# A change to a kernel

A Trainium2 kernel in raw Bass. Each change is traced through the code before it is run; then its result is given, and at the end why.

## The inputs

From the reference program:

~~~python
D_MODEL = 2048
BATCH = 1
SEQ = 1024
DEPTH = 1
DEC_BATCH = 1
DEC_SEQ = 64
PAST_LEN = 256
CHUNK = 64
E_POOL = 1024
N_POOL_GROUPS = 4
POOL_GROUP = E_POOL // N_POOL_GROUPS
POOL_WINDOWS = (2, 4, 8, 16)
POOL_BUF = max(POOL_WINDOWS) - 1
E_CONV = 1024
CONV_WIDTH = 3
CONV_BUF = CONV_WIDTH - 1
SPLIT_SIZES = (E_POOL, E_POOL, E_CONV, E_CONV, E_CONV, E_CONV, D_MODEL, D_MODEL)
IN_COLS = sum(SPLIT_SIZES)
SPLIT_IDX = tuple(int(i) for i in np.cumsum(SPLIT_SIZES)[:-1])
EPS = 1e-6
kernel_name = 'hybrid_pool_shortconv_gated_stream_step'
_drawn_inputs = setup_inputs
def setup_inputs(seed: int = 0) -> dict:
    key = jax.random.key(seed)
    ks = jax.random.split(key, 14)
    f32 = jnp.float32
    return {
        'x_prompt': jax.random.normal(ks[0], (BATCH, SEQ, D_MODEL), f32),
        'x_sample': jax.random.normal(ks[1], (DEC_BATCH, DEC_SEQ, D_MODEL), f32),
        'state_pool': jax.random.normal(ks[2], (DEPTH, DEC_BATCH, POOL_BUF, E_POOL), f32),
        'state_conv': jax.random.normal(ks[3], (DEPTH, DEC_BATCH, CONV_BUF, E_CONV), f32),
        'norm_g': 1.0 + 0.02 * jax.random.normal(ks[4], (DEPTH, D_MODEL), f32),
        'w_in': jax.random.normal(ks[5], (DEPTH, D_MODEL, IN_COLS), f32) * D_MODEL ** -0.5,
        'b_gate': 0.02 * jax.random.normal(ks[6], (DEPTH, 2 * D_MODEL), f32),
        'w_pool_mix': jax.random.normal(ks[7], (DEPTH, N_POOL_GROUPS, POOL_GROUP, POOL_GROUP), f32) * POOL_GROUP ** -0.5,
        'pool_scale': 1.0 + 0.02 * jax.random.normal(ks[8], (DEPTH, E_POOL), f32),
        'w_conv': jax.random.normal(ks[9], (DEPTH, CONV_WIDTH, E_CONV), f32) * CONV_WIDTH ** -0.5,
        'w_proj_pool': jax.random.normal(ks[10], (DEPTH, E_POOL, D_MODEL), f32) * E_POOL ** -0.5,
        'w_proj_conv': jax.random.normal(ks[11], (DEPTH, E_CONV, D_MODEL), f32) * E_CONV ** -0.5,
        'w_out': jax.random.normal(ks[12], (DEPTH, D_MODEL, D_MODEL), f32) * D_MODEL ** -0.5,
        'final_norm_g': 1.0 + 0.02 * jax.random.normal(ks[13], (D_MODEL,), f32),
    }
def setup_inputs(seed=0):
    import zlib
    import numpy as np
    out = dict(_drawn_inputs(seed))
    spreads = {}
    factors = {}
    for name, (base, spread) in spreads.items():
        noise = np.random.default_rng([zlib.crc32(name.encode()), seed]).standard_normal(out[name].shape)
        drawn = base * np.exp(spread * noise) if base else spread * noise
        out[name] = __import__('jax').numpy.asarray(drawn.astype(out[name].dtype))
    for name, factor in factors.items():
        out[name] = (out[name] * factor).astype(out[name].dtype)
    return out
~~~

## The kernel

This version passes the check below. Parts that the changes do not touch are left out, as marked.

~~~python
from contextlib import ExitStack
import concourse.bass as bass
from concourse import mybir
F32 = mybir.dt.float32
F32R = mybir.dt.float32r
ALU = mybir.AluOpType
ACT = mybir.ActivationFunctionType
P = 128
EPS = 1e-6
WINDOWS = (2, 4, 8, 16)
def bass_hybrid_stream_step(nc, x_prompt, x_sample, state_pool, state_conv, norm_g, w_in, b_gate,
                            w_pool_mix, pool_scale, w_conv, w_proj_pool, w_proj_conv, w_out,
                            final_norm_g, y_prompt, y_sample, new_pool_prompt, new_conv_prompt,
                            new_pool_sample, new_conv_sample):
    _, SEQ, D = x_prompt.shape
    DEC = x_sample.shape[1]
# ... lines 17 to 21 left out
    HALO = POOL_BUF + CONV_BUF
    TOK = SEQ + DEC
    TH = TOK // 2
    HC = TH // 2
# ... lines 26 to 28 left out
    KQ = 4
    NG = E // GROUP
    R = 4
# ... lines 32 to 36 left out
    NQ = 7
# ... lines 38 to 40 left out
    ORDER, KIND = [], []
# ... lines 42 to 51 left out
    H0, H1, YA, YB, M0, M1 = range(6)
    SIZES = (NIN, NIN, NOUT, NOUT)
    FIRST = [sum(SIZES[:ph]) for ph in range(5)]
# ... lines 55 to 58 left out
        return max(ph for ph in range(4) if FIRST[ph] <= g)
    def is_partial(g):
        return phase(g) == H1
    NC = 2
    SLOT0 = NC * NQ - 4 * NC
    CLASSIC = ((0, 0), (1, 0), (2, 1), (3, 1), (0, 2), (1, 2), (2, 3), (3, 3))
    COUPLED = [FIRST[ph + 1] - 2 for ph in (H0, H1, YA, YB)]
    TURN = ((0, 0), (0, 1), (0, 2), (1, 0), (0, 3), (1, 1), (0, 4), (1, 2), (0, 5), (1, 3), (0, 6), (1, 4), (1, 5),
            (1, 6))
    TURN0 = ((0, 1), (0, 0), (1, 0), (0, 2), *TURN[4:])
    STARTS = (FIRST[YA], FIRST[YB])
    START_TURN = (*((0, q) for q in range(NQ - 1)), (1, 0), (0, NQ - 1), *((1, q) for q in range(1, NQ)))
    assert all(a % 2 == 0 for a in COUPLED)
    QUAD0 = 6
    QUADS = range(QUAD0, COUPLED[H0], 2)
# ... lines 74 to 79 stand in the diff
    for g in range(NC, NP):
        if g - 1 in COUPLED or g - 1 in QUADS:
            continue
        if g - 1 in STARTS:
# ... lines 84 to 90 stand in the diff
    NS = n_slots
    SLOT = {e: s for s, e in AT_SLOT.items()}
    def in_quad(g):
# ... lines 94 to 99 stand in the diff
        if s >= NC * NQ:
            return 8 * NC + s - NC * NQ + 1
        g, i = divmod(s - SLOT0, 4)
        return 8 * g + 4 + i + 1
    def split_of_slot(n):
# ... lines 105 to 114 stand in the diff
        RAW_BEFORE[2 * a + 4] = 2 * a
        RAW_BEFORE[2 * a + 5] = 2 * a + 2
        RAW_BEFORE[2 * a + 6] = 2 * a + 1
    RAW_BEFORE[2 * QUAD0 + 3] = 2 * QUAD0 - 1
# ... lines 119 to 126 stand in the diff
    RAW_X, RAW_Y = 3, 4
    RAW_TILE, RAW_COUNT = {}, {}
# ... lines 129 to 134 left out
    ACT_Q = (0, 1, 2, 6)
    act_count, dve_count = {}, {}
    na = nd = 0
    for s in range(SLOT0, NS):
        g, q = pair_of(s)
        by_act = g < NC or not is_partial(g) and q in ACT_Q
        by_dve = not by_act
# ... lines 142 to 147 stand in the diff
        if by_act:
            na += 1
            act_count[s] = na
    def ring(g):
        ph = phase(g)
        if ph in (H0, H1):
# ... lines 154 to 156 left out
        ph = phase(g)
# ... lines 158 to 162 left out
        ph, j = phase(g), position(g)
# ... lines 164 to 169 left out
    with ExitStack() as ctx:
        def sem(name):
            return ctx.enter_context(nc.semaphore(name))
        def tile(name, shape, dt=F32):
            return ctx.enter_context(nc.sbuf_tensor(name, [P, *shape], dt))
        OPS_B = NQ * KQ * 2 * TH * 4
        PB_B = 2 * TOK * 4
# ... lines 177 to 179 left out
        DS_B = 2 * 2 * HC * 4
        XE0 = OPS_B
        PB0 = XE0 + XE_B
        WS0 = PB0 + 3 * PB_B
# ... lines 184 to 193 left out
        def at(name, offset, shape, dt=F32):
            n = 4
            for k in shape:
                n *= k
            assert offset + n <= ARENA, name
            return nc.alloc_sbuf_tensor_at(name, [P, *shape], dt, offset=base + offset)
        ops = at("ops", 0, [NQ, KQ, 2, TH], F32R)
# ... lines 201 to 213 left out
        ma = [at(f"ma{c}", DS0 + c * TOK * 4, [TOK]) for c in range(2)]
        so = at("so", DS0, [E])
        tb_in = at("tb_in", XE0, [4, TH])
# ... lines 217 to 224 stand in the diff
        xn = [at(f"xn{t}", place * OP_B + t0 * D * 4, [D])
              for t, (place, t0) in enumerate(((0, 0), (0, 1), (5, 0), (5, 1), (6, 0), (3, 0), (3, 1), (1, 0), (1, 1)))]
        h1raw = at("h1raw", 2 * OP_B, [3, KQ, TOK])
# ... lines 228 to 239 left out
        hi = at("hi", HI0, [R, KQ * P], F32R)
        lo = at("lo", LO0, [R, KQ * P], F32R)
        sb = at("sb", SB0, [3, KQ * P])
# ... lines 243 to 281 left out
        gates = nc.dram_tensor("gates", (4 * NG, P, 2, TOK), F32, kind="Internal").ap()
        part_a = nc.dram_tensor("part_a", (NOUT, P, 2, TOK), F32, kind="Internal").ap()
# ... lines 284 to 291 stand in the diff
        def in_couple(g):
            return g in COUPLED or g - 1 in COUPLED
        def bank(s):
# ... lines 295 to 300 stand in the diff
                other = third = 2 + g % 2
            if g - 1 in STARTS:
                chain = 3
            k = third if q in (1, 3) else other if q == 5 else chain
# ... lines 305 to 311 stand in the diff
        def target(s):
            g, q = pair_of(s)
            c, th = TARGET[q]
            if g < NC:
                g, i = divmod(s - SLOT0, 4)
                th, c = divmod(i, 2)
            return out_tile(g)[:, c, th * TH:(th + 1) * TH].rearrange("p (b n) -> p b n", n=HC)
        def quad_target(s):
# ... lines 320 to 333 stand in the diff
            yield 0, k * HC + POOL_BUF, n
            if n < HC:
# ... lines 336 to 338 left out
        def f32(a):
            return a.bitcast(F32)
# ... lines 341 to 358 left out
        first_hi = sem("first_hi")
# ... lines 360 to 367 stand in the diff
        b01_landed = sem("b01_landed")
        raw_landed = [sem(f"raw_landed{k}") for k in range(5)]
        s_made = sem("s_made")
        w_hi = sem("w_hi")
        w_lo = sem("w_lo")
        product_done = sem("product_done")
        act_drained = sem("act_drained")
        dve_drained = sem("dve_drained")
# ... lines 376 to 454 left out
            return raw_tile(m).rearrange("p (kt c) -> p kt c", c=2 * P)
# ... lines 456 to 471 stand in the diff
            if q >= NQ:
                return True, sums_of(g, q), quad_sum(g, q)
# ... lines 474 to 483 left out
        SCALED_IN_TURN = tuple(t for t in SQUARE_TURN if t in (2, 3))
        SCALED_ACT = (5, 8, 6)
        SCALED_DVE = (0, 1, 4, 7)
        COPIED_ACT = ((6, 1), (8, 1),)
# ... lines 488 to 494 stand in the diff
            return y_prompt[0, t * P:(t + 1) * P, :] if t < SEQ // P else y_sample[0]
# ... lines 496 to 510 left out
        for ph in (H1, YA, YB):
# ... lines 512 to 523 left out
            for c in range(2):
                MERGED_AT[both[c]] = (g, c)
# ... lines 526 to 540 stand in the diff
        T2_OFF = ((11, 13, 14, 15, 18, 20, 21, 22, 25, 26, 27, 28), (21, 21, 22, 22, 23, 23, 24, 25, 28, 29, 30, 32))
        T2_AT_SLOT = {}
# ... lines 543 to 548 stand in the diff
        REST_AFTER = {(0, 3): 0, (4, 3): 2, (5, 3): 1, (6, 0): 3}
        REST_TILE = (3, 0, 3, 1)
# ... lines 551 to 565 left out
        USES = 8
# ... lines 567 to 628 left out
        FIRST_SUMS = ((T1, B12, B11), (T2, B22, T1), (T3, B22, B12), (T4, B21, T2))
# ... lines 630 to 648 left out
        def wait_product_drained(eng, s):
            if s in act_count:
                eng.wait_ge(act_drained, act_count[s])
            if s in dve_count:
                eng.wait_ge(dve_drained, dve_count[s])
# ... lines 654 to 669 left out
        def _(sp):
            def load_weights(m):
                if m >= 2 * NP:
                    return
# ... lines 674 to 686 stand in the diff
                    if g < NC:
# ... lines 688 to 693 stand in the diff
                        else:
                            sp.wait_ge(w_lo, split_of_slot(SLOT[g - 1, L6]))
                            sp.wait_ge(s_made, sums_of(g, 3))
# ... lines 697 to 702 stand in the diff
                kind, i = (KIND[j - 3], (j - 3 - CONV0) // 4) if j >= 3 else (None, 0)
                if j < 3:
                    sp.wait_ge(pb_stored[ring(g)], stored_after[g - 4])
                elif kind == "xa":
                    sp.wait_ge(dve_drained, dve_count[SLOT[before, 6]])
# ... lines 708 to 711 left out
                else:
                    sp.wait_ge(pb_stored[ring(g)], stored_after[before])
# ... lines 714 to 716 left out
            def load_operand(ph, o):
                if o == 0:
# ... lines 719 to 721 left out
                    for i in range(KQ):
# ... lines 723 to 728 stand in the diff
                    if ph == YB and o == 0:
# ... lines 730 to 733 left out
                else:
                    sp.wait_ge(product_done, done_of(SLOT[FIRST[ph] - 1, o]))
# ... lines 736 to 812 left out
            for s in range(NC * NQ, NS):
# ... lines 814 to 817 left out
                if s in QUAD_LOADS:
                    for m in QUAD_LOADS[s]:
# ... lines 820 to 829 stand in the diff
                        sp.dma_start(f32(b01(c)), kept_b[c]).then_inc(b01_landed, 16)
                if q == 0 and r is None and not in_quad(g):
# ... lines 832 to 933 left out
        def _(pool):
# ... lines 935 to 979 left out
            def store_blocks(g, ph, kt):
# ... lines 981 to 983 left out
                store_sums([(p, k) for _, p, k in SUMS].index((ph, kt)))
                pool.dma_start(opq[ph][:, 2:4, kt, :], own[:, 1, 0:2 * n].rearrange("p (b n) -> p b n", n=n)) \
# ... lines 986 to 992 stand in the diff
                    wait_product_drained(pool, SLOT0 + 4 * g + 3)
                for q in range(3, NQ) if g >= NC else ():
                    wait_product_drained(pool, SLOT[g, q])
            def store_pair(g):
# ... lines 997 to 999 left out
                if ph == H0:
                    whole_pair(g)
                    pool.dma_start(part[j], out_tile(g)[:, :, :].rearrange("p c t -> p (c t)")).then_inc(pb_stored[k], 16)
# ... lines 1003 to 1041 left out
            for s in range(NC * NQ, NS):
# ... lines 1043 to 1056 left out
                    store_pair(g - 1)
                if s - 1 in SUMS_AT and ph == H0:
# ... lines 1059 to 1067 stand in the diff
            pool.wait_ge(product_done, done_of(NS - 1))
            wait_x_split(pool, YB)
# ... lines 1070 to 1086 left out
        def _(pe):
# ... lines 1088 to 1116 left out
            def first_product(g, i):
# ... lines 1118 to 1131 left out
                terms(i % 2, (SLOT0 + 4 * g + n) % R, ops[:, place], 4 * g + n + 1, (first_hi, first_lo, f + 2),
                      i in (0, 1, 4, 5))
# ... lines 1134 to 1141 stand in the diff
                if (a, q) == (QUAD0, L6):
                    pe.wait_ge(t4_landed, 32)
                b = bank(s)
                for w, half in ((hi, 0), (hi, 1), (lo, 0)):
                    if w is lo:
                        pe.wait_ge(w_lo, split_of_slot(s))
                    elif half == 0:
                        pe.wait_ge(w_hi, split_of_slot(s))
# ... lines 1150 to 1168 stand in the diff
                    return
                after_couple = g - 2 in COUPLED
# ... lines 1171 to 1300 left out
            def turn_states():
# ... lines 1302 to 1304 left out
                for k in range(KE):
                    mm = nc.tensor.transpose(flat[3][0:2 * HALO, k * P:(k + 1) * P], tails[:, k, :], ident[:, :])
# ... lines 1307 to 1321 left out
            for s in range(NC * NQ, NS):
                g, q = AT_SLOT[s]
                ph, j = phase(g), g - FIRST[phase(g)]
                if ph == H1 and j < CONV0 and j % 4 == 3 and q >= 3:
# ... lines 1326 to 1332 stand in the diff
            for p, q, t in EVENTS:
                if q < NQ:
# ... lines 1335 to 1338 left out
        def _(act):
            def split_hi(n):
# ... lines 1341 to 1343 left out
                if n >= SLOT0 + R:
                    act.wait_ge(product_done, done_of(n - R))
                if is_sum:
                    act.wait_ge(s_made, k)
                else:
                    act.wait_ge(raw_landed[RAW_TILE[k]], 16 * RAW_COUNT[k])
                nc.scalar.activation(split_of(hi, n), src, ACT.Copy).then_inc(w_hi, 1)
            def quad_drain(s):
                g, q = AT_SLOT[s]
                a = first_of(g)
                if (g, q) in ((a, 0), (a, L1)):
# ... lines 1355 to 1360 stand in the diff
                    dst, src = quad_target(s)[:, 1, :], psum(s)[:, 1, :]
                elif (g, q) == (a + 1, 0):
# ... lines 1363 to 1365 left out
                nc.scalar.copy(dst, src).then_inc(act_drained, 1)
            def t2_round(c, k):
                for i in (2,) if k == 7 else (0, 1, 2):
                    act.wait_ge(t2_made[c], 7 if k == 7 else 9)
                    nc.scalar.copy(t2[c][i][:, :, 0, :], t2_raw[c][i][:, :, 1, :]).then_inc(t2_hi[c], 1)
# ... lines 1371 to 1722 left out
        def _(dve):
# ... lines 1724 to 1729 left out
            def quad_weight_sum(a, q):
                if q == L1:
                    dve.wait_ge(raw_landed[RAW_TILE[2 * a + 3]], 16 * RAW_COUNT[2 * a + 3])
                    one, other, op = quad_block(a, 1, 0), quad_block(a, 1, 1), ALU.add
                elif q == L2:
                    dve.wait_ge(s_made, sums_of(a, L1))
                    one, other, op = quad_sum(a, L1), quad_block(a, 0, 0), ALU.subtract
                elif q == L3:
                    dve.wait_ge(s_made, sums_of(a, L2))
                    one, other, op = quad_block(a, 0, 1), quad_sum(a, L2), ALU.subtract
# ... lines 1740 to 1753 stand in the diff
                m = 2 * g
# ... lines 1755 to 1758 left out
                elif q == 2:
                    dve.wait_ge(s_made, sums_of(g, 1))
                    a, b, op = sb_of(g, 1), raw_block(g, 0, 0), ALU.subtract
                elif q == 3:
                    dve.wait_ge(s_made, sums_of(g, 2))
                    a, b, op = raw_block(g, 0, 1), sb_of(g, 2), ALU.subtract
# ... lines 1765 to 1770 stand in the diff
                b = a + 1
                after_act = {(a, 3): (a, 2), (a, 4): (a, L2), (a, L0): (a, 0), (a, L2): (a, 0), (a, L3): (a, L2),
                             (a, L4): (a, L1), (a, L5): (a, L0), (b, 0): (a, L1), (a, L6): (b, 0), (b, 3): (b, 2),
                             (b, 4): (b, 2)}[g, q]
                after_dve = {(a, 4): (a, L3), (a, L3): (a, L2), (a, L5): (a, 4), (b, 0): (a, L4), (b, 4): (a, L4)}
                dve.wait_ge(act_drained, act_count[SLOT[after_act]])
                if (g, q) in after_dve:
                    dve.wait_ge(dve_drained, dve_count[SLOT[after_dve[g, q]]])
                dve.wait_ge(product_done, done_of(s))
# ... lines 1780 to 1787 left out
                each = nc.vector.tensor_tensor(own, own, src, ALU.add)
                if q == 4:
                    own = out_tile(g)[:, 1, 0:TH].rearrange("p (b n) -> p b n", n=HC)
                    each = nc.vector.tensor_tensor(own, own, psum(s), ALU.add)
                each.then_inc(dve_drained, 1)
            def t2_step(c, k):
# ... lines 1794 to 1797 left out
                    return f32(block[:, :, 0, :]), f32(block[:, :, 1, :])
# ... lines 1799 to 1804 stand in the diff
                if k in (2, 4, 6, 7, 8):
                    dve.wait_ge(t2_made[c], k)
                if k == 7:
                    dve.wait_ge(t2_hi[c], 1)
                if k == 8:
                    dve.wait_ge(t2_kept, 16 * c + 16)
                if k >= 9:
                    dve.wait_ge(t2_hi[c], k - 7)
# ... lines 1813 to 1816 left out
                if k == 2:
                    dst, one, other, op = t1, spare_a, t1, ALU.subtract
                if k == 3:
                    dst, (one, other), op = spare_b, whole(b_block(c, 1, 1)), ALU.add
                if k == 4:
                    dst, one, other, op = t_2, spare_b, t1, ALU.subtract
                if k == 5:
                    dst, (one, other), op = t3, whole(b_block(c, 1, 0)), ALU.add
                if k == 6:
                    dst, one, other, op = t3, t3, t_2, ALU.subtract
                if k == 8:
                    dst, one, other, op = t3, spare_b, spare_a, ALU.subtract
                if k == 7 or k >= 9:
                    i = 2 if k == 7 else k - 9
                    dst, one, other, op = t2[c][i][:, :, 1, :], t2_raw[c][i][:, :, 1, :], f32(t2[c][i][:, :, 0, :]), \
                        ALU.subtract
                nc.vector.tensor_tensor(dst, one, other, op).then_inc(t2_made[c], 1)
# ... lines 1834 to 1839 stand in the diff
                    return
                c, th = TARGET[q]
                if is_partial(g):
                    if q == 0 and is_kept(g - 1):
                        dve.wait_ge(act_drained, act_count[SLOT[g - 1, 6]])
                        dve.wait_ge(dve_drained, dve_count[SLOT[g - 1, 5]])
# ... lines 1846 to 1852 left out
                if phase(g) == H1 and KIND[g - FIRST[H1]] == "xa" and q >= 3:
                    b = bank(s)
                    src = pb[ring(g)]
                    for k, b0, n in ((0, 0, HC), (1, 0, HC)) if th == 0 else \
# ... lines 1857 to 1859 left out
                        each = nc.vector.tensor_tensor(xe[:, c, e0:e0 + n], ps[b][:, k, b0:b0 + n],
# ... lines 1861 to 2359 left out
def kernel(**inputs):
# ... lines 2361 to 2366 left out
    for name in _INS:
        a = _np.ascontiguousarray(inputs[name])
        arrays[f"in_{name}_dram"] = a
        args.append(nc.dram_tensor(f"in_{name}_dram", a.shape, _mybir.dt.from_np(a.dtype), kind="ExternalInput").ap())
# ... lines 2371 to 2375 left out
    for i, shape in enumerate(outs):
        args.append(nc.dram_tensor(f"out_{i}_dram", tuple(shape), _mybir.dt.float32, kind="ExternalOutput").ap())
# ... lines 2378 to 2380 left out
~~~

## The check

Each version is built for the chip and then run in the instruction-level simulator with its race detector on. The run must end, and the outputs must be finite and agree with the reference within bounds. A version can fail by a data race, a semaphore race, a deadlock, NaN or inf, wrong values, a read of memory that it has not written, or a refusal by the build. The simulator fills memory that was never written with NaN and refuses most reads of bytes that still belong to an earlier tile.

## Change 1, to the kernel above

~~~diff
--- before.py
+++ after.py
@@ -74,6 +74,15 @@
     L0, L1, L2, L3, L4, L5, L6 = range(NQ, 2 * NQ)
     QUAD_TURN = ((0, 0), (0, L0), (0, 1), (0, L1), (0, 2), (0, L2), (0, 3), (0, L3), (0, 4), (0, L4), (0, L5), (1, 0),
                  (0, L6), (1, 1), (1, 2), (1, 3), (1, 4))
+    Q0, Q1, Q2, Q3, Q4, Q5, Q6 = range(2 * NQ, 3 * NQ)
+    LINK_TURN = ((0, 0), (0, L1), (0, 1), (0, L0), (0, 2), (0, Q0), (0, Q1), (0, L2), (0, 4), (0, L3), (0, Q2), (0, Q3),
+                 (1, 0), (0, Q4), (0, Q5), (0, L5), (1, 2), (0, L4), (0, Q6), (1, 1), (0, L6), (1, 4))
+    FIRST_LINK_TURN = ((0, 0), (0, L1), (0, 1), (0, L0), (0, 2), (0, 3), (0, L2), (0, 4), (0, L3), (1, 0), (0, L5),
+                       (1, 2), (0, L4), (1, 1), (0, L6), (1, 4))
+    LAST_LINK_TURN = (*LINK_TURN, (1, 3))
+    LINKS = QUADS[2:]
+    QUAD_TURNS = {a: QUAD_TURN if a == QUAD0 else FIRST_LINK_TURN if a == QUAD0 + 2 else
+                  LAST_LINK_TURN if a == QUADS[-1] else LINK_TURN for a in QUADS}
     assert (COUPLED[H0] - QUAD0) % 2 == 0
     AT_SLOT, BASE = {}, {}
     n_slots = NC * NQ
@@ -84,7 +93,7 @@
             BASE[g] = BASE[g - 1] + NQ
             continue
         BASE[g] = n_slots
-        for b, q in QUAD_TURN if g in QUADS else TURN0 if g == COUPLED[H0] else TURN if g in COUPLED else \
+        for b, q in QUAD_TURNS[g] if g in QUADS else TURN0 if g == COUPLED[H0] else TURN if g in COUPLED else \
                 START_TURN if g in STARTS else ((0, q) for q in range(NQ)):
             AT_SLOT[n_slots] = (g + b, q)
             n_slots += 1
@@ -94,6 +103,10 @@
         return QUAD0 <= g < COUPLED[H0]
     def first_of(g):
         return g - (g - QUAD0) % 2
+    def in_late_quad(g):
+        return in_quad(g) and first_of(g) > QUAD0
+    def is_linked(g):
+        return LINKS[0] - 1 <= g <= LINKS[-1]
     def pair_of(s):
         return AT_SLOT[s] if s in AT_SLOT else divmod(s, NQ)
     def done_of(s):
@@ -105,10 +118,26 @@
         return n - SLOT0 + 1
     def sums_of(g, q):
         return SUM_COUNT[g, q]
-    SUM_COUNT = {}
+    LATER_SUMS = {}
+    for a in QUADS[1:]:
+        s0 = BASE[a]
+        if a in LINKS:
+            LATER_SUMS |= {s0 + 4: [(a, 3)], s0 + 14: [(a + 1, 1)], s0 + 16: [(a + 1, 3)], s0 + 18: [(a + 1, 4)]}
+        else:
+            LATER_SUMS |= {s0 + 10: [(a + 1, 1)], s0 + 11: [(a + 1, 3)], s0 + 13: [(a + 1, 4)]}
+    MOVED_SUMS = {e for own in LATER_SUMS.values() for e in own}
+    def has_own_sum(n):
+        return AT_SLOT[n][1] % NQ in (1, 2, 3, 4) and AT_SLOT[n] not in MOVED_SUMS
+    SUM_COUNT, SUM_HOME = {}, {}
     for s in range(NC * NQ, NS):
-        if AT_SLOT[s][1] % NQ in (1, 2, 3, 4):
-            SUM_COUNT[AT_SLOT[s]] = len(SUM_COUNT) + 1
+        for e in ([AT_SLOT[s]] if has_own_sum(s) else []) + LATER_SUMS.get(s, []):
+            SUM_HOME[e] = len(SUM_COUNT) % 3
+            SUM_COUNT[e] = len(SUM_COUNT) + 1
+    for a in QUADS[1:]:
+        SUM_HOME |= {(a, 1): 0, (a, 2): 2, (a, 4): 2, (a + 1, 1): 0, (a + 1, 2): 2, (a + 1, 4): 2, (a + 1, 3): 3,
+                     (a, 3): 4 if a in LINKS else 0, (a, L1): 1, (a, L2): 1, (a, L3): 1, (a, L4): 1}
+        if a in LINKS:
+            SUM_HOME |= {(a, Q1): 0, (a, Q2): 0, (a, Q3): 2, (a, Q4): 0}
     RAW_BEFORE = {m: m - 3 for m in range(3, 2 * NP)}
     for a in COUPLED:
         del RAW_BEFORE[2 * a + 3]
@@ -119,8 +148,8 @@
     for a in QUADS:
         RAW_BEFORE[2 * a + 2] = 2 * a
         RAW_BEFORE[2 * a + 4] = 2 * a + 1
-        RAW_BEFORE[2 * a + 5] = 2 * a + 3
-        RAW_BEFORE[2 * a + (7 if a + 2 in QUADS else 6)] = 2 * a + 2
+        RAW_BEFORE[2 * a + 5] = 2 * a + (2 if a == QUAD0 else 3)
+        RAW_BEFORE[2 * a + (7 if a + 2 in QUADS else 6)] = 2 * a + (3 if a == QUAD0 else 2)
     COUPLE_H1 = 2 * COUPLED[H0] + 1
     del RAW_BEFORE[COUPLE_H1]
     RAW_BEFORE[COUPLE_H1 + 5] = COUPLE_H1 - 2
@@ -142,6 +171,11 @@
         if in_quad(g):
             by_act = q in (0, 1, 2, L0, L1, L2, L6)
             by_dve = q in (3, 4, L0, L2, L3, L4, L5, L6) or (g, q) == (first_of(g) + 1, 0)
+        if in_late_quad(g):
+            second = g == first_of(g)
+            by_act = q in (0, 1, L0, L1, L2, L6) or q == 2 and not (second and is_linked(g))
+            by_dve = q in (3, 4) or q >= NQ and q != L1 or \
+                q == 2 and second and is_linked(g) or not second and (q == 0 or q == 1 and is_linked(g))
         if by_dve:
             nd += 1
             dve_count[s] = nd
@@ -217,8 +251,10 @@
         ts = {ph: at(f"ts{ph}", WS0, [4, TH if ph < M0 else AH]) for ph in (H1, YA, YB, M0, M1)}
         waiting = {ph: {o: at(f"waiting{ph}_{o}", WS0, [KQ, TH]) for o in (0, 6)} for ph in (H1, YA, YB)}
         T2_AT = ((DS0, DS0 + DS_B, WS0), (WS0 + DS_B, XE0, XE0 + DS_B))
-        t2 = [[at(f"t2_{c}{i}", o, [2, 2, HC], F32R) for i, o in enumerate(T2_AT[c])] for c in (0, 1)]
-        t2_raw = [[at(f"t2_raw{c}{i}", o, [2, 2, HC]) for i, o in enumerate(T2_AT[c])] for c in (0, 1)]
+        t2 = [[at(f"t2_{c}{i}", o, [2, 2, HC], F32R) for i, o in enumerate(T2_AT[c % 2])] for c in (0, 1, 2)]
+        t2_raw = [[at(f"t2_raw{c}{i}", o, [2, 2, HC]) for i, o in enumerate(T2_AT[c % 2])] for c in (0, 1, 2)]
+        ta = at("ta", XE0, [2, 2, 2, HC], F32R)
+        s3 = at("s3", WS0 + DS_B, [2, KQ * P])
         raw_y = at("raw_y", DS0, [2 * KQ * P])
         raw_x = {ph: at(f"raw_x{ph}", XE0, [2 * KQ * P]) for ph in (H0, H1, YA, YB)}
         OP_B = KQ * 2 * TH * 4
@@ -284,8 +320,9 @@
         opq = {ph: nc.dram_tensor(f"opq{ph}", (P, 8, KQ, TH if ph < M0 else AH), F32, kind="Internal").ap()
                for ph in (H1, YA, YB, M0, M1)}
         raw_b = nc.dram_tensor("raw_b", (P, KD, DEC), F32, kind="Internal").ap()
-        kept_b = nc.dram_tensor("kept_b", (2, P, 2, 2, HC), F32, kind="Internal").ap()
-        kept_t = nc.dram_tensor("kept_t", (2, P, 2, 2, HC), F32, kind="Internal").ap()
+        kept_b = nc.dram_tensor("kept_b", (3, P, 2, 2, HC), F32, kind="Internal").ap()
+        kept_t = nc.dram_tensor("kept_t", (3, P, 2, 2, HC), F32, kind="Internal").ap()
+        kept_p = nc.dram_tensor("kept_p", (3, P, 2, 2, 2, HC), F32, kind="Internal").ap()
         low = nc.dram_tensor("low", (2, NQ, P, KQ, AH), F32, kind="Internal").ap()
         ps = [ctx.enter_context(nc.psum_tensor(f"ps{b}", [P, 2, 512], F32)) for b in range(4)]
         flat = [b[:, :, :].rearrange("p b n -> p (b n)") for b in ps]
@@ -295,6 +332,10 @@
             g, q = pair_of(s)
             if in_quad(g):
                 x = (first_of(g) - QUAD0) // 2 % 2
+                if q >= 2 * NQ:
+                    return 2
+                if in_late_quad(g) and g != first_of(g) and q in (1, 3):
+                    return 1 - x
                 return {0: x, 2: x, 4: x, 1: 2, 3: 2, L0: 3, L2: 3, L4: 3, L6: 3, L1: 1 - x, L3: 1 - x, L5: 1 - x}[q]
             chain, other, third = g % 2, 1 - g % 2, 2
             if in_couple(g):
@@ -305,7 +346,12 @@
             if g < NC:
                 k = (s - SLOT0) % 2
             return k
+        def link_half(q):
+            return 1 if q in (Q1, Q3, Q5) else 0
         def psum(s):
+            q = pair_of(s)[1]
+            if q >= 2 * NQ:
+                return ps[2][:, link_half(q), 0:HC]
             return ps[bank(s)][:, :, 0:HC]
         def out_tile(g):
             return pb_first if g == 0 else pb_second if g == 1 else pb[ring(g)]
@@ -320,14 +366,23 @@
             a, q = AT_SLOT[s]
             b, half = TARGET[q - NQ]
             return out_tile(a + b)[:, :, half * HC:(half + 1) * HC]
+        def link_target(s):
+            a, q = AT_SLOT[s]
+            own = out_tile(a if q in (Q1, Q4, Q6) else a - 1)
+            half = TH + (0 if q in (Q0, Q5, Q6) else HC)
+            return own[:, 0, half:half + HC]
+        def bank_halves(s):
+            q = pair_of(s)[1]
+            return [(2, link_half(q))] if q >= 2 * NQ else [(bank(s), 0), (bank(s), 1)]
         BANK_BEFORE, last_on = {}, {}
         for s in range(NC * NQ, SLOT[COUPLED[H0] + 1, 6] + 1):
-            BANK_BEFORE[s] = last_on[bank(s)] if bank(s) in last_on else None
-            last_on[bank(s)] = s
+            BANK_BEFORE[s] = sorted({last_on[k] for k in bank_halves(s) if k in last_on})
+            last_on |= {k: s for k in bank_halves(s)}
+        SPLIT_OPS = (5, 6, 3)
         def b01(c):
-            return ops[:, 5 + c, 0:2, :, HC:TH]
+            return ops[:, SPLIT_OPS[c], 0:2, :, HC:TH]
         def b_block(c, j, k):
-            return ops[:, 5 + c, 2 * j:2 * j + 2, :, k * HC:(k + 1) * HC]
+            return ops[:, SPLIT_OPS[c], 2 * j:2 * j + 2, :, k * HC:(k + 1) * HC]
         V_B, V_S, V_W = 0, 2 * KD, 2 * KD + KE
         def quarter(k):
             n = min(HC, SEQ - k * HC)
@@ -360,8 +415,12 @@
         first_lo = sem("first_lo")
         h1_stored = sem("h1_stored")
         t_made = sem("t_made")
-        t2_made = [sem(f"t2_made{c}") for c in range(2)]
-        t2_hi = [sem(f"t2_hi{c}") for c in range(2)]
+        t2_made = [sem(f"t2_made{c}") for c in range(3)]
+        t2_hi = [sem(f"t2_hi{c}") for c in range(3)]
+        pieces_stored = sem("pieces_stored")
+        ta_landed = sem("ta_landed")
+        t4_third_landed = sem("t4_third_landed")
+        b01_third_landed = sem("b01_third_landed")
         t2_kept = sem("t2_kept")
         b01_kept = sem("b01_kept")
         t4_landed = sem("t4_landed")
@@ -456,16 +515,27 @@
         def raw_block(g, c, h):
             return raw_pair(2 * g + h)[:, :, c * P:(c + 1) * P]
         def sb_of(g, q):
-            return sb[:, (sums_of(g, q) - 1) % 3, :].rearrange("p (kt c) -> p kt c", c=P)
+            home = SUM_HOME[g, q]
+            own = s3[:, home - 3, :] if home >= 3 else sb[:, home, :]
+            return own.rearrange("p (kt c) -> p kt c", c=P)
+        def link_block(g, j):
+            return sb_of(g, 3)[:, 2 * j:2 * j + 2, :]
+        def link_sum(a, q):
+            return sb[:, SUM_HOME[a, q], 0:2 * P].rearrange("p (kt c) -> p kt c", c=P)
         def quad_block(a, b, j):
             return raw_pair(2 * (a + b) + 1)[:, 2 * j:2 * j + 2, :]
         def quad_sum(a, q):
-            return sb[:, (sums_of(a, q) - 1) % 3, :].rearrange("p (kt c) -> p kt c", c=2 * P)
+            return sb[:, SUM_HOME[a, q], :].rearrange("p (kt c) -> p kt c", c=2 * P)
         def prep_source(n):
             g, q = pair_of(n)
             if g < NC:
                 m, c = divmod(n - SLOT0, 2)
                 return False, m, raw_block(m // 2, c, m % 2)
+            if q in (Q0, Q5, Q6):
+                own, j = {Q0: (g - 1, 0), Q5: (g - 1, 1), Q6: (g, 1)}[q]
+                return True, sums_of(own, 3), link_block(own, j)
+            if q >= 2 * NQ:
+                return True, sums_of(g, q), link_sum(g, q)
             if q in (L0, L5, L6):
                 b, j = {L0: (0, 0), L5: (0, 1), L6: (1, 1)}[q]
                 return False, 2 * (g + b) + 1, quad_block(g, b, j)
@@ -488,7 +558,10 @@
         def all_turned(tiles, a):
             return max(TURNED[t, a] for t in tiles)
         def split_of(t, n):
-            return t[:, n % R, :].rearrange("p (kt c) -> p kt c", c=2 * P if n in AT_SLOT and AT_SLOT[n][1] >= NQ else P)
+            q = AT_SLOT[n][1] if n in AT_SLOT else 0
+            if q >= 2 * NQ:
+                return t[:, n % R, 0:2 * P].rearrange("p (kt c) -> p kt c", c=P)
+            return t[:, n % R, :].rearrange("p (kt c) -> p kt c", c=2 * P if q >= NQ else P)
         def x_rows(t):
             return x_prompt[0, t * P:(t + 1) * P, :] if t < SEQ // P else x_sample[0]
         def y_rows(t):
@@ -526,15 +599,24 @@
         INPUT_DONE = {SLOT[g, 6] + 1: g - FIRST[H1] for g in range(FIRST[H1], FIRST[YA])}
         STORED_AT = {SLOT[g, 6] + 1: g for g in range(NC, NP - 2) if not in_quad(g)}
         for a in QUADS:
-            STORED_AT[SLOT[a, L5] + 2] = a
-            STORED_AT[SLOT[a + 1, 4] + 1] = a + 1
+            STORED_AT[SLOT[a, Q6 if a in LINKS else L5] + 2] = a
+            if a + 2 in LINKS:
+                STORED_AT[SLOT[a + 2, Q5] + 2] = a + 1
+            else:
+                STORED_AT[SLOT[a + 1, 4 if a == QUAD0 else 3] + 1] = a + 1
         del STORED_AT[BASE[FIRST[YB]]]
         STORED_AT[BASE[FIRST[YB]] + 2] = FIRST[YB] - 1
         QUAD_LOADS = {BASE[QUAD0 - 1] + 4: (2 * QUAD0 + 3,)}
         for a in QUADS:
-            last = a + 2 not in QUADS
-            for k, m in (((1, 2 * a + 2), (4, 2 * a + 5), (6, 2 * a + 4), (7, 2 * a + 7), (11, 2 * a + 6)) if last else
-                         ((1, 2 * a + 2), (6, 2 * a + 4), (9, 2 * a + 5), (11, 2 * a + 7))):
+            if a == QUAD0:
+                at_slots = ((1, 2 * a + 2), (6, 2 * a + 4), (9, 2 * a + 7), (11, 2 * a + 5))
+            elif a not in LINKS:
+                at_slots = ((4, 2 * a + 2), (9, 2 * a + 4), (10, 2 * a + 7), (12, 2 * a + 5))
+            elif a + 2 in QUADS:
+                at_slots = ((5, 2 * a + 2), (14, 2 * a + 4), (15, 2 * a + 7), (17, 2 * a + 5))
+            else:
+                at_slots = ((5, 2 * a + 2), (9, 2 * a + 5), (14, 2 * a + 4), (15, 2 * a + 6), (19, 2 * a + 7))
+            for k, m in at_slots:
                 QUAD_LOADS[BASE[a] + k] = (m,)
         T2_STEPS = 12
         t2_at = BASE[NC]
@@ -543,6 +625,16 @@
         for c in (0, 1):
             for k, o in enumerate(T2_OFF[c]):
                 T2_AT_SLOT.setdefault(t2_at + o, []).append((c, k))
+        for k, o in enumerate((1, 2, 3, 4, 5, 6, 7, 9, 12, 13, 14, 15)):
+            T2_AT_SLOT.setdefault(BASE[QUAD0 + 2] + o, []).append((2, k))
+        PIECE_STEPS = (L1, L2, L4)
+        PIECES = [(a, q) for a in QUADS[1:] for q in PIECE_STEPS]
+        PIECE_AT = {}
+        for a, q in PIECES:
+            if q == L1:
+                PIECE_AT[BASE[a - 2] + 13 if a == QUAD0 + 2 else SLOT[a - 2, L4] + 1] = (a, q)
+            else:
+                PIECE_AT[SLOT[a, PIECE_STEPS[PIECE_STEPS.index(q) - 1]] + 1] = (a, q)
         LAST = BASE[NP - 2]
         PARTS = ((0, 0), (0, 1), (1, 1), (1, 0))
         NM = len(PARTS)
@@ -674,13 +766,13 @@
                 if RAW_TILE[m] == RAW_X:
                     ph = phase(m // 2)
                     if ph == H0:
-                        sp.wait_ge(product_done, done_of(SLOT[QUADS[-1], L2]))
+                        sp.wait_ge(product_done, done_of(SLOT[QUADS[-1], L4]))
                     if ph == H1:
                         sp.wait_ge(yb_made, 2 * NG)
                     if ph in (YA, YB):
                         wait_x_split(sp, ph - 1)
                 elif RAW_TILE[m] == RAW_Y:
-                    sp.wait_ge(product_done, done_of(SLOT[QUADS[-1], L1]))
+                    sp.wait_ge(product_done, done_of(SLOT[QUADS[-1], Q1]))
                 elif m >= 3:
                     before = RAW_BEFORE[m]
                     g, h = divmod(before, 2)
@@ -688,6 +780,11 @@
                         sp.wait_ge(w_lo, 4 * g + 2 * h + 2)
                     elif h == 0:
                         sp.wait_ge(s_made, sums_of(g, 4))
+                    elif in_late_quad(g):
+                        if g in QUADS:
+                            sp.wait_ge(s_made, sums_of(g, L4))
+                        else:
+                            sp.wait_ge(w_lo, split_of_slot(SLOT[g - 1, L6]))
                     elif in_quad(g):
                         if g in QUADS:
                             sp.wait_ge(w_lo, split_of_slot(SLOT[g, L5]))
@@ -697,6 +794,14 @@
                     else:
                         sp.wait_ge(w_lo, split_of_slot(SLOT[g, 6]))
                 sp.dma_start(raw_pair(m), weights_of(m // 2, m % 2)).then_inc(raw_landed[RAW_TILE[m]], 16)
+            def load_pieces(a, q):
+                n = PIECES.index((a, q))
+                if n == 0:
+                    sp.wait_ge(product_done, done_of(SLOT[QUAD0, L4]))
+                    sp.wait_ge(pieces_stored, 96)
+                else:
+                    sp.wait_ge(product_done, done_of(SLOT[PIECES[n - 1]]))
+                sp.dma_start(f32(ta[:, :, :, :, :]), kept_p[PIECE_STEPS.index(q)]).then_inc(ta_landed, 16)
             def load_partial(g):
                 j = position(g)
                 before = g - 3
@@ -723,6 +828,8 @@
                         if ph > H1:
                             wait_pair_stored(sp, where("za" if ph == YA else "zb", i))
                 if o in waiting[ph]:
+                    if ph == H1 and o == 0:
+                        sp.wait_ge(w_lo, split_of_slot(SLOT[QUADS[-1] + 1, 3]))
                     if ph == YA and o == 0:
                         sp.wait_ge(yb_made, 2 * NG)
                         sp.wait_ge(tb_stored, 16 * SUMMED[YB])
@@ -820,10 +927,19 @@
                         load_weights(m)
                 if s == BASE[QUAD0]:
                     sp.wait_ge(product_done, done_of(SLOT[QUAD0 - 1, 6]))
-                    sp.wait_ge(b01_kept, 32)
+                    sp.wait_ge(b01_kept, 48)
                     sp.wait_ge(t2_kept, 32)
                     for c in (0, 1):
                         sp.dma_start(f32(b01(c)), kept_t[c]).then_inc(t4_landed, 16)
+                if s in PIECE_AT:
+                    load_pieces(*PIECE_AT[s])
+                if s == BASE[LINKS[0]] + 3:
+                    sp.wait_ge(product_done, done_of(SLOT[QUAD0 + 2, 3]))
+                    sp.wait_ge(t2_kept, 48)
+                    sp.dma_start(f32(b01(2)), kept_t[2]).then_inc(t4_third_landed, 16)
+                if s == SLOT[QUADS[-1], Q6] + 1:
+                    sp.wait_ge(product_done, done_of(SLOT[QUADS[-1], Q6]))
+                    sp.dma_start(f32(b01(2)), kept_b[2]).then_inc(b01_third_landed, 16)
                 if s == SLOT[QUADS[-1], L6] + 1:
                     sp.wait_ge(product_done, done_of(SLOT[QUADS[-1], L6]))
                     for c in (0, 1):
@@ -986,7 +1102,12 @@
                     .then_inc(pb_stored[ring(g)], 16)
             def whole_pair(g):
                 if in_quad(g):
-                    for e in ((g, L2), (g, L5)) if g in QUADS else ((g, 2), (g, 4)):
+                    last = ((g, L2), (g, L5)) if g in QUADS else ((g, 2), (g, 4))
+                    if in_late_quad(g) and g in QUADS:
+                        last += ((g, Q6),) if g in LINKS else ()
+                    elif in_late_quad(g):
+                        last = (g - 1, L6), (g, 4), (g + 1, Q5) if is_linked(g) else (g, 3)
+                    for e in last:
                         wait_product_drained(pool, SLOT[e])
                     return
                 if g < NC:
@@ -1059,9 +1180,14 @@
                     store_sums(SUMS_AT[s - 1])
                 if s == BASE[QUAD0 - 1]:
                     pool.wait_ge(first_lo, NF)
-                    for c in (0, 1):
+                    for c in (0, 1, 2):
                         pool.dma_start(kept_b[c], f32(b01(c))).then_inc(b01_kept, 16)
                 for c in (0, 1):
+                    for i in range(3):
+                        if (c, 9 + i) in T2_AT_SLOT.get(s, ()):
+                            pool.wait_ge(t2_made[c], 10 + i)
+                            pool.dma_start(kept_p[i, :, c], f32(t2[c][i][:, :, :, :])).then_inc(pieces_stored, 16)
+                for c in (0, 1, 2):
                     if (c, 7) in T2_AT_SLOT.get(s, ()):
                         pool.wait_ge(t2_made[c], 8)
                         pool.dma_start(kept_t[c], f32(t2[c][2][:, :, :, :])).then_inc(t2_kept, 16)
@@ -1134,8 +1260,10 @@
             def quad_product(s):
                 a, q = AT_SLOT[s]
                 i = q - NQ
-                if BANK_BEFORE[s] is not None:
-                    wait_product_drained(pe, BANK_BEFORE[s])
+                for before in BANK_BEFORE[s]:
+                    wait_product_drained(pe, before)
+                if a > QUAD0 and q in PIECE_STEPS:
+                    pe.wait_ge(ta_landed, 16 * PIECES.index((a, q)) + 16)
                 if a == QUAD0 and q in (L1, L2, L4):
                     for c in (0, 1):
                         pe.wait_ge(t2_made[c], T2_STEPS - {L1: 2, L2: 1, L4: 0}[q])
@@ -1150,19 +1278,42 @@
                     for kt in range(2):
                         for c in (0, 1):
                             k = 2 * kt + c
-                            operand = (b_block(c, 0, 0), t2[c][0], t2[c][1], b_block(c, 1, 1), t2[c][2],
+                            t = t2[c] if a == QUAD0 else [ta[:, c, :, :, :]] * 3
+                            operand = (b_block(c, 0, 0), t[0], t[1], b_block(c, 1, 1), t[2],
                                        b_block(c, 1, 0), b01(c))[i]
                             mm = nc.tensor.matmul(ps[b][:, c, 0:HC], w[:, s % R, k * P:(k + 1) * P],
                                                   operand[:, kt, half, :],
                                                   start=i in (0, 1, 5) and kt == 0 and w is hi and half == 0,
                                                   stop=kt == 1 and w is lo, skip_group_check=i not in (0, 1, 5))
                 mm.then_inc(product_done, 1)
+            def link_product(s):
+                a, q = AT_SLOT[s]
+                i = q - 2 * NQ
+                for before in BANK_BEFORE[s]:
+                    wait_product_drained(pe, before)
+                if a == LINKS[0] and q in (Q1, Q2, Q4):
+                    pe.wait_ge(t2_made[2], T2_STEPS - {Q1: 2, Q2: 1, Q4: 0}[q])
+                if (a, q) == (LINKS[0], Q6):
+                    pe.wait_ge(t4_third_landed, 16)
+                operand = (b_block(2, 0, 0), t2[2][0], t2[2][1], b_block(2, 1, 1), t2[2][2], b_block(2, 1, 0), b01(2))[i]
+                for w, half in ((hi, 0), (hi, 1), (lo, 0)):
+                    if w is lo:
+                        pe.wait_ge(w_lo, split_of_slot(s))
+                    elif half == 0:
+                        pe.wait_ge(w_hi, split_of_slot(s))
+                    for kt in range(2):
+                        mm = nc.tensor.matmul(psum(s), w[:, s % R, kt * P:(kt + 1) * P], operand[:, kt, half, :],
+                                              start=i in (0, 1, 5) and kt == 0 and w is hi and half == 0,
+                                              stop=kt == 1 and w is lo, skip_group_check=i not in (0, 1, 5))
+                mm.then_inc(product_done, 1)
             def product(s):
                 g, q = AT_SLOT[s]
                 ph, j = phase(g), g - FIRST[phase(g)]
                 if ph == H0 and g > NC:
-                    if BANK_BEFORE[s] is not None:
-                        wait_product_drained(pe, BANK_BEFORE[s])
+                    for before in BANK_BEFORE[s]:
+                        wait_product_drained(pe, before)
+                    if (g, q) == (QUADS[-1] + 1, 3):
+                        pe.wait_ge(b01_third_landed, 16)
                     if (g, q) == (COUPLED[H0], 5):
                         pe.wait_ge(b01_landed, 32)
                     terms(bank(s), s % R, ops[:, q], split_of_slot(s), None, q in (0, 1, 5))
@@ -1326,7 +1477,9 @@
                     mix(j // 4, q - 3)
                 if ph == YA and j == 2 and q == 2:
                     turn_states()
-                if q >= NQ:
+                if q >= 2 * NQ:
+                    link_product(s)
+                elif q >= NQ:
                     quad_product(s)
                 else:
                     product(s)
@@ -1355,6 +1508,9 @@
                     own = a if q == 0 else a + 1
                     act.wait_ge(pb_stored[ring(own)], stored_before[own])
                 act.wait_ge(product_done, done_of(s))
+                if (g, q) == (a, 1) and is_linked(a):
+                    own = out_tile(a)[:, 0, TH:TOK].rearrange("p (b n) -> p b n", n=HC)
+                    nc.scalar.copy(own, psum(s))
                 if q == L1:
                     dst, src = quad_target(s), psum(s)
                 elif q >= NQ:
@@ -1740,14 +1896,32 @@
                 else:
                     one, other, op = quad_block(a, 0, 0), quad_block(a, 1, 0), ALU.subtract
                 nc.vector.tensor_tensor(quad_sum(a, q), one, other, op).then_inc(s_made, 1)
+            def link_weight_sum(a, q):
+                dve.wait_ge(s_made, sums_of(a, {Q1: 3, Q2: Q1, Q3: Q2, Q4: 3}[q]))
+                if q == Q1:
+                    one, other, op = link_block(a, 0), link_block(a, 1), ALU.add
+                elif q == Q2:
+                    one, other, op = link_sum(a, Q1), link_block(a - 1, 0), ALU.subtract
+                elif q == Q3:
+                    one, other, op = link_block(a - 1, 1), link_sum(a, Q2), ALU.subtract
+                else:
+                    one, other, op = link_block(a - 1, 0), link_block(a, 0), ALU.subtract
+                nc.vector.tensor_tensor(link_sum(a, q), one, other, op).then_inc(s_made, 1)
             def weight_sum(n):
-                if n >= NS or AT_SLOT[n] not in SUM_COUNT:
+                if n >= NS:
                     return
-                g, q = AT_SLOT[n]
+                if has_own_sum(n):
+                    one_weight_sum(*AT_SLOT[n])
+                for e in LATER_SUMS.get(n, ()):
+                    one_weight_sum(*e)
+            def one_weight_sum(g, q):
                 if SUM_COUNT[g, q] == 1:
                     dve.wait_ge(x_turned, len(TURNS))
                 if SUM_COUNT[g, q] == 4:
                     dve.wait_ge(w_lo, split_of_slot(NC * NQ + 1))
+                if q >= 2 * NQ:
+                    link_weight_sum(g, q)
+                    return
                 if q >= NQ:
                     quad_weight_sum(g, q)
                     return
@@ -1765,6 +1939,37 @@
                 else:
                     a, b, op = raw_block(g, 0, 0), raw_block(g, 1, 0), ALU.subtract
                 nc.vector.tensor_tensor(sb_of(g, q), a, b, op).then_inc(s_made, 1)
+            def late_quad_drain(s):
+                g, q = AT_SLOT[s]
+                a = first_of(g)
+                b = a + 1
+                after_act = {(a, 2): (a, 1), (a, 3): (a, 2), (a, L0): (a, 0), (a, L2): (a, 0), (a, 4): (a, L2),
+                             (b, 0): (a, L1), (b, 1): (b, 2), (b, 3): (b, 2), (a, L6): (b, 0), (b, 4): (a, L6)}
+                after_dve = {(a, L3): (a, 4), (a, L5): (a, 4), (a, L4): (b, 0), (b, 4): (a, L4),
+                             (a, Q0): (a - 1, 1), (a, Q1): (a, 2), (a, Q2): (a - 1, 1), (a, Q3): (a, Q2),
+                             (a, Q4): (a, Q1), (a, Q5): (a, Q0), (a, Q6): (a, 2)}
+                if (g, q) in after_act:
+                    dve.wait_ge(act_drained, act_count[SLOT[after_act[g, q]]])
+                if (g, q) in after_dve:
+                    dve.wait_ge(dve_drained, dve_count[SLOT[after_dve[g, q]]])
+                dve.wait_ge(product_done, done_of(s))
+                if q >= 2 * NQ:
+                    own, src = link_target(s), psum(s)
+                elif q in (L0, L2, L6):
+                    own, src = quad_target(s)[:, 0, :], psum(s)[:, 0, :]
+                elif q >= NQ:
+                    own, src = quad_target(s), psum(s)
+                elif (g, q) == (b, 0):
+                    own, src = target(s)[:, 1, :], psum(s)[:, 1, :]
+                elif q == 1:
+                    own, src = out_tile(g)[:, 0, TH:TOK].rearrange("p (b n) -> p b n", n=HC), psum(s)
+                else:
+                    own, src = target(s), psum(s)
+                each = nc.vector.tensor_tensor(own, own, src, ALU.add)
+                if q == 4:
+                    own = out_tile(g)[:, 1, 0:TH].rearrange("p (b n) -> p b n", n=HC)
+                    each = nc.vector.tensor_tensor(own, own, psum(s), ALU.add)
+                each.then_inc(dve_drained, 1)
             def quad_drain(s):
                 g, q = AT_SLOT[s]
                 a = first_of(g)
@@ -1799,6 +2004,9 @@
                 if (c, k) == (0, 0):
                     dve.wait_ge(first_lo, NF)
                     dve.wait_ge(pb_stored[ring(0)], stored_after[0])
+                if (c, k) == (2, 0):
+                    dve.wait_ge(product_done, done_of(SLOT[QUAD0, L4]))
+                    dve.wait_ge(pieces_stored, 96)
                 if (c, k) in ((0, 5), (1, 0)):
                     dve.wait_ge(tb_stored, 16 * SUMMED[H1])
                     dve.wait_ge(tb_rest_stored, 16 * SUMMED[H1])
@@ -1834,6 +2042,9 @@
             def drain(s):
                 g, q = pair_of(s)
                 if s not in dve_count:
+                    return
+                if in_late_quad(g):
+                    late_quad_drain(s)
                     return
                 if in_quad(g):
                     quad_drain(s)
~~~

### Trace

1. The hunks in order.
 - Turns: Q0..Q6 = 14..20, with LINK_TURN, FIRST_LINK_TURN and LAST_LINK_TURN. LINKS = QUADS[2:].
 - BASE uses QUAD_TURNS.
 - Sums: LATER_SUMS, SUM_HOME and SUM_COUNT are rebuilt. RAW_BEFORE changes for QUAD0.
 - Late quads get a new by_act/by_dve.
 - SBUF: t2 gets a third set aliasing set 0; ta is at XE0; s3 is at WS0+DS_B.
 - DRAM: kept_b and kept_t grow to 3; kept_p is new.
 - PSUM: bank 2 is split into halves for Q products, and BANK_BEFORE becomes a list.
 - SPLIT_OPS = (5, 6, 3).
 - New semaphores, loads, stores and waits; link_product, link_weight_sum and late_quad_drain.

2. Turn lengths. A quad's L-level is 7 products over two pairs; one quad covers g and g+1. QUAD_TURN has 17 entries: (0,0..4), L0..L6 and (1,0..4). LINK_TURN in order is (0,0) 0, L1 1, (0,1) 2, L0 3, (0,2) 4, Q0 5, Q1 6, L2 7, (0,4) 8, L3 9, Q2 10, Q3 11, (1,0) 12, Q4 13, Q5 14, L5 15, (1,2) 16, L4 17, Q6 18, (1,1) 19, L6 20, (1,4) 21. FIRST_LINK_TURN is 0,0; L1; 0,1; L0; 0,2; 0,3; L2; 0,4; L3; 1,0; L5; 1,2; L4; 1,1; L6; 1,4, or 16 entries. It has no (1,3), because the Q products of the next quad combine (b,3) of this quad with (a,3) of the next. LINK_TURN lacks both (0,3) and (1,3), and LAST adds (1,3) at 22. Each Q set therefore replaces two q=3 products, which is consistent.

3. Does every use of SLOT[.., 3] name an existing slot? The printed uses are SLOT[QUADS[-1]+1, 3] (exists in LAST) and SLOT[QUAD0+2, 3] (exists in FIRST). In whole_pair, (g, 3) is used only when the pair is not linked, which is the last b. STORED_AT for the last a uses (a+1, 3), which exists. Nothing is missing.

4. Weight sums. has_own_sum(n) tests q%7 in 1..4 and not moved. Q1..Q4 (15..18) give 1..4, and L1..L4 (8..11) give 1..4. For LINKS, SUM (a,3) comes at s0+4, although (a,3) has no slot of its own; Q4 needs (a,3), as does Q1. Slot order of sums in a LINK quad:
 - L1 (1), (a,1) (2), then slot 4: own (a,2) followed by (a,3).
 - Q1 (6), L2 (7), (a,4) (8), L3 (9), Q2 (10), Q3 (11), Q4 (13).
 - Slot 14 (b,1), slot 16 own (b,2) followed by (b,3), L4 (17), slot 18 (b,4).
 Since (b,2) reads the (b,1) sum, made at 14, the order holds.

5. Homes of the sums in sb.
 - (a,1)=0, (a,2)=2, (a,3)=4 (3 for b), (a,4)=2, L1..L4=1, Q1=0, Q2=0, Q3=2, Q4=0.
 - (a,2)→2 is written at slot 4's sum, then (a,4)→2 at slot 8's, then Q3→2 at 11's, (b,2)→2 at 16's, (b,4)→2 at 18's.
 - Overwriting home 2 requires that the consumer's splits are complete. The old scheme rotated mod 3, and its guard is not printed here. Besides the `s_made` waits for the sums it reads, one_weight_sum prints only the x_turned and w_lo count-4 waits.
 - With no printed guard, how is reuse of home 2 held? The sum is called as weight_sum(n) for a look-ahead n, in a Vector stream that also does the low split of earlier slots. The low split reads the sum on Vector itself and subtracts hi, so it waits on w_hi.
 - Program order on Vector then only issues the low split of a previous sum before the new sum if the split runs earlier; that alone does not show the split complete. For the old scheme, home reuse came three sums later. Here L1→1, L2→1, L3→1, L4→1 are successive in place, and L2 reads L1's home while writing it: `one = quad_sum(a, L1)`, output quad_sum(a, L2), same bytes, elementwise. The split of L1 must precede it.

6. Is that order held when the gap is smallest? The L1 slot is 1 and L2 is 7, six apart; L2 to L3 is slots 7 to 9, two apart. In a FIRST quad, L2 is 6 and L3 is 8, again two. Q1 (6) to Q2 (10) is four, Q3 (11) is home 2 after (a,4) at 8, three. (a,2) and (a,3) are both called at slot 4 with homes 2 and 4, so no clash. Home 0: Q1 at 6 overwrites (a,1) at 2, four apart; Q4 at 13 overwrites Q2 at 10; (b,1) is called at 14, one slot after Q4 at 13.

7. The last item is the closest: (b,1) is made by weight_sum(s0+14) into home 0, where Q4's sum was made by weight_sum(s0+13). If the stream is weight_sum(n+k) followed by split_lo(n+k'), with the split running at or after the sum of the same slot and before the next slot's sum, Q4's split at 13 precedes (b,1)'s sum at 14. Does every other pair conform? (a,1) sum at slot 2 and (b,1) of the preceding quad (home 0, product slot 19) are separated by slots 20, 21, 0 and 1. (b,2) at 16 and (b,4) called at 18, with (b,2)'s product at 16, conform. The pattern places each overwrite at least one slot past the consumer's slot. The stream itself is among the lines left out.

8. (b,4)'s sum for a LINK quad is at 18, with product 21; Q6 at 18 reads link_block(a,1), the (a,3) home 4, as its own raw source. (a,3) of the next quad is made at next slot 4, after Q6. Home 3, (b,3), is made at slot 16, after Q5 (14), the last reader of (a-1,3). In the FIRST quad (b,3) is at s0+11, product (1,2), after (b,2)'s own sum, since has_own_sum comes first in weight_sum.

9. Raw tiles. For late a, (a,4) reads raw(a,0,0) and raw(a,1,0). L4 reads quad_block(a,0,0) and quad_block(a,1,0). Load waits for raw 2a wait on s_made (a,4), and for 2a+1 on s_made L4. L5's split reads raw 2a+1 at slot 15, before L4's sum at 17, on Vector; its hi split on ScalarE precedes its lo split through w_hi. For 2a+3, the wait is w_lo of L6. These close.

10. Bank 2 halves. Q0, Q2, Q4 and Q6 use half 0; Q1, Q3 and Q5 use half 1. Chain by half:
 - half 0: Q0 (start), Q2 i=2, no start, Q4 and Q6 accumulate.
 - half 1: Q1 (start), Q3 accumulates, Q5 starts anew.
 ps[b] is [128, 2, 512] fp32, so each half is a 2 KiB bank, and separate starts do not clear each other, as the Trainium skill states for a zero region. Q1 plus Q3 in one chain and Q5 restarting after Q3 drained matches the indices (0, 1, 5) of the parent.

11. Does another product touch bank 2 between? In late quads q=1 and 3 of a give bank 2; (0,1) at slot 2 precedes Q0 at 5, and (0,3) is absent in LINK. For b, q in (1,3) gives bank 1-x. BANK_BEFORE for Q0 is the (0,1) slot, whose drain is awaited. In the last quad (1,3) at 22 uses 1-x. It accumulates there after (1,1) without start, since start is for q in (0,1,5). L1, L3 and L5 also use 1-x: L5 at 15, then (1,1) at 19 starts, closing that.

12. Bank x: (0,0), (0,2), (0,4), then (1,0), (1,2), (1,4) all x. Bank 3: L0, L2, L4, L6. Order L0 (3), L2 (7), L4 (17), L6 (20): L6 is i=6 accumulating. L1 (1), L3 (9) on 1-x: the preceding quad had its x equal to this 1-x, last (1,4) at 21, and L1 waits its drain through BANK_BEFORE.

13. Drain values. (a,1) for linked a: ScalarE copies target, then adds a second copy to [0, TH:TOK]. Parent algebra: P0, P2, P4.. chain in one bank, and P1 starts in another. Q3 for th=1 goes to out_tile(a-1); Q1, Q4 and Q6 to a. link_target halves are TH for Q0, Q5, Q6 and TH+HC otherwise. In L, TARGET[q-NQ] gives the same shape: 0→own half, consistent with Q0/Q5 in pair a-1.

14. Ordering of adds on [0, TH:TOK]. For linked a, by_dve covers q=2 via target and after_act (a,2): (a,1); Q1 after (a,2), Q4 after Q1, Q6 after (a,2). Q6 first half and Q1/Q4 second half are disjoint. For b, (b,1) adds after ScalarE (b,2); Q0 of the next quad waits DVE (a-1,1). Q2 after (a-1,1), Q3 after Q2, Q5 after Q0. All closed. (a,4): (a,L2) touches [0/1, HC:TH]; (a,L3) after (a,4).

15. The t2 third set aliases set 0. (2,0) waits done L4 of QUAD0, the last reader of t2[c][2], and pieces_stored 96 = 6×16. L1 and L2 readers come earlier on TensorE. ta at XE0 overlaps T2_AT[1][1..2]; load_pieces waits the same pair. T2 set 0 sits at DS0, DS0+DS_B and WS0; ta from XE0 spans 2×2×2×HC×4 = 4·TH·4 = two DS_B, and s3 is at WS0+DS_B, t2[1][0]'s place. s3's first write is the (b,3) sum of QUAD0+2 at slot 11, a Vector instruction after t2 steps (2,0) at slot 1, which wait for all readers of set 1.

16. kept_p[q] loads: pieces_stored counts six stores, so 96 is complete. ta is one buffer; piece n waits product PIECES[n-1], and ta_landed 16(n+1) counts serialized DMAs. PIECE_AT for L1 of QUAD0+2 is BASE+13 of QUAD0, one past L6... L4 in QUAD_TURN is slot 9, before 13.

17. ops[:, 3] is b01(2): q=3 in ordinary products reads ops[3]. QUAD0 and QUAD0+1 use (.,3), as does QUAD0+2 at slot 5. The kept_t load waits SLOT[QUAD0+2, 3] from BASE[LINKS[0]]+3; but t2 steps for set 2 read b01(2) and b_block(2) in ops[3] only at k = 0, 1, 3 and 5, slots 1, 2, 4 and 6. kept_t[2] is stored after k=7, and t2_kept 48. Steps 1, 3 and 5 read b_block(2,…), and step 0 reads b01(2); these precede step 7. The reload overwrites b01, which only Q6 reads. Restoration waits Q6 of the last quad, and (QUADS[-1]+1, 3) waits b01_third_landed.

18. t2 step 8 waits `t2_kept >= 16*c+16` = 48 for c=2, met by three serialized stores on one Pool stream. Sets 0 and 1 as before. `t2_made` for k=7 waits 7 and pool waits 8. The raw-load sites for the WS0 area (load_operand H1, o=0) gain the w_lo wait of (QUADS[-1]+1, 3), covering s3; RAW_X waits L4, covering ta; RAW_Y waits Q1 (slot 6 of the last quad).

19. RAW_Y is at DS0, size 2·KQ·P·4 = 4096 bytes; t2[2][0] at DS0 is read by Q1, and t2[2][1] at DS0+DS_B by Q2. DS_B = 16·HC; with TOK=1088, HC=272, DS_B=4352 bytes. 4096 < 4352, so raw_y lies inside t2[2][0], whose last reader is Q1, as the new wait says. XE0's raw_x is likewise 4096 bytes within ta (8704), last read by L4.

20. Weighing. Values, banks and semaphores resolve in the printed lines; the riskiest access is the sb home reuse of step 7, resting on an unprinted stream, next to the ops[3] swap, closed by `sp.wait_ge(product_done, done_of(SLOT[QUAD0 + 2, 3]))` and the `t2_kept` wait. The forecast is a pass, with the residual risk a race on a reused sum home.

Verdict before the run: it passes the check (chance of passing: 69 in 100).

### Result

The version failed with a data race.

~~~text
PsumBankConflict: PSUM bank conflict (core 0): Activation READ(ps0) and the earlier DVE READ(ps0) both use PSUM bank 0, partitions 0-31, and nothing orders them: the earlier instruction is DVE instruction #232 and engine Activation is only synchronized with DVE instructions through #227.
Prior Instruction I-26614 : DVE TensorTensor wait:S[product_done]>=75 out=[dt.float32@pb0_57_set+544:[[2176, 128], [1, 544]]] in=[dt.float32@pb0_57_set+544:[[2176, 128], [1, 544]], dt.float32@ps0_set:[[1024, 128], [512, 2], [1, 272]]] op=AluOpType.add  update:S[dve_drained]++1
Current Instruction I-22827 : ACT TensorCopy wait:S[product_done]>=75 out=[dt.float32@pb0_57_set+1632:[[2176, 128], [1, 544]]] in=[dt.float32@ps0_set:[[1024, 128], [512, 2], [1, 272]]]  update:S[act_drained]++1
~~~

## Why change 1 failed

Another version passed the same check. Against the failing version:

~~~diff
--- before.py
+++ after.py
@@ -129,9 +129,11 @@
     def has_own_sum(n):
         return AT_SLOT[n][1] % NQ in (1, 2, 3, 4) and AT_SLOT[n] not in MOVED_SUMS
     SUM_COUNT, SUM_HOME = {}, {}
+    ring_at = 0
     for s in range(NC * NQ, NS):
         for e in ([AT_SLOT[s]] if has_own_sum(s) else []) + LATER_SUMS.get(s, []):
-            SUM_HOME[e] = len(SUM_COUNT) % 3
+            SUM_HOME[e] = ring_at % 3
+            ring_at = 1 if in_late_quad(e[0]) else ring_at + 1
             SUM_COUNT[e] = len(SUM_COUNT) + 1
     for a in QUADS[1:]:
         SUM_HOME |= {(a, 1): 0, (a, 2): 2, (a, 4): 2, (a + 1, 1): 0, (a + 1, 2): 2, (a + 1, 4): 2, (a + 1, 3): 3,
@@ -1914,7 +1916,26 @@
                     one_weight_sum(*AT_SLOT[n])
                 for e in LATER_SUMS.get(n, ()):
                     one_weight_sum(*e)
+            def wait_sum_read(g, q):
+                a = first_of(g)
+                b = a + 1
+                if a in LINKS:
+                    read = {(a, L2): (a, L1), (a, L3): (a, L2), (a, L4): (a, L3), (a, 4): (a, 2), (a, Q1): (a, 1),
+                            (a, Q2): (a, Q1), (a, Q3): (a, 4), (a, Q4): (a, Q2), (b, 1): (a, Q4), (b, 2): (a, Q3),
+                            (b, 3): (a, Q5), (b, 4): (b, 2), (a, 1): (a - 1, 1), (a, 2): (a - 1, 4),
+                            (a, L1): (a - 2, L4)}
+                    if a - 2 in LINKS:
+                        read[a, 3] = a - 2, Q6
+                else:
+                    read = {(a, L2): (a, L1), (a, L3): (a, L2), (a, L4): (a, L3), (a, 3): (a, 1), (a, 4): (a, 2),
+                            (b, 1): (a, 3), (b, 2): (a, 4), (b, 4): (b, 2)}
+                if (g, q) in read:
+                    dve.wait_ge(w_lo, split_of_slot(SLOT[read[g, q]]))
+                if (g, q) in ((a, Q4), (b, 4)):
+                    dve.wait_ge(s_made, sums_of(*{(a, Q4): (a, Q3), (b, 4): (b, 3)}[g, q]))
             def one_weight_sum(g, q):
+                if in_late_quad(g):
+                    wait_sum_read(g, q)
                 if SUM_COUNT[g, q] == 1:
                     dve.wait_ge(x_turned, len(TURNS))
                 if SUM_COUNT[g, q] == 4:
@@ -1944,7 +1965,7 @@
                 a = first_of(g)
                 b = a + 1
                 after_act = {(a, 2): (a, 1), (a, 3): (a, 2), (a, L0): (a, 0), (a, L2): (a, 0), (a, 4): (a, L2),
-                             (b, 0): (a, L1), (b, 1): (b, 2), (b, 3): (b, 2), (a, L6): (b, 0), (b, 4): (a, L6)}
+                             (b, 0): (a, L1), (b, 1): (b, 1), (b, 3): (b, 2), (a, L6): (b, 0), (b, 4): (a, L6)}
                 after_dve = {(a, L3): (a, 4), (a, L5): (a, 4), (a, L4): (b, 0), (b, 4): (a, L4),
                              (a, Q0): (a - 1, 1), (a, Q1): (a, 2), (a, Q2): (a - 1, 1), (a, Q3): (a, Q2),
                              (a, Q4): (a, Q1), (a, Q5): (a, Q0), (a, Q6): (a, 2)}
~~~

The clash is one product drained by two engines at once. For a linked second pair, `by_act` holds for `q in (0, 1, ...)` and `by_dve` for `not second and (q == 0 or q == 1 and is_linked(g))`, so (b, 1) goes to both. ScalarE copies the whole product to `target(s)`; VectorE adds the whole product into `out_tile(g)[:, 0, TH:TOK]`.

`done_of` gives s + 3, so the 75 is slot 72: `BASE[8]` is 59, and offset 13 of `FIRST_LINK_TURN` is (9, 1), whose bank is 1 - x = 0. The offsets agree: 1632 = 1088 + 544 (c = 1, second half), and 544 is `TH` in c = 0.

`late_quad_drain` has `(b, 1): (b, 2)`, an earlier ScalarE drain. Neither read of ps0 therefore waits for the other, and the two may overlap. The earlier kernel gave (b, 1) to ScalarE alone.

The repair's `(b, 1): (b, 1)` makes VectorE wait for this copy: a cure, and it still covers (b, 2), since ScalarE is FIFO. The other two hunks do not concern this pair.

The deciding rule is the message's, and the Trainium skill's PSUM page agrees: ScalarE and VectorE reads overlapping in one bank and quadrant raise `PSUM_COLLISION` and mostly return wrong data. A run on the chip would raise that error and mostly read wrong values if the two overlapped (no such run was made).

The trace in hindsight. Step 14 went wrong at "All closed"; its "(b,1) adds after ScalarE (b,2)" is true but not enough. It ordered the destination tile only and took the entry `(b, 1): (b, 2)` as sufficient, never asking which engine else reads the same product. The new `by_act`/`by_dve` expressions, noted in step 1, show (b, 1) in both sets, and `psum(s)` covers both halves for both engines; the other shared drains, L0, L2, L6 and (b, 0), have VectorE take half 0 or half 1 alone. Steps 10 to 12 traced only TensorE's chains and the waits before a product, not the two drains after it.

Step 13 also reverses ScalarE's copies for a linked (a, 1): the copy to `[0, TH:TOK]` is printed first.

Step 20's "Values, banks and semaphores resolve in the printed lines" is false for the same reason. Steps 5 to 7 and 20 named reuse of a sum home as the leftover risk. No run here reported it; the passing version adds `wait_sum_read` and `ring_at` there, so it carries explicit waits for late quads.

To carry over. When a change gives one PSUM product a second draining engine, check that one drain waits for the other drain of that same product or that the two read different banks, not merely that their destinations are ordered.
